# A change to a kernel

A Trainium2 kernel in Tile. Each change is traced through the code before it is run; then its result is given, and at the end why.

## The inputs

From the reference program:

~~~python
D_MODEL = 1024
BATCH = 1
SEQ = 1024
DEPTH = 1
GRID_W = 64
CTX_LEN = 256
N_MIXERS = 2
N_MOD = 6
NORM_EPS = 1e-6
NA_HEADS = 16
NA_HEAD_DIM = D_MODEL // NA_HEADS
NA_WIN_H = 8
NA_WIN_W = 16
HY_FILTER_WIDTH = 64
HY_EMB_DIM = 33
HY_BANDS = (HY_EMB_DIM - 1) // 2
HY_SHORT_WIDTH = 3
HY_DECAY_TARGET = 1e-2
HY_SHORT_DECAY_PCT = 0.3
HY_LONG_DECAY_PCT = 1.5
D_FF = 2816
FFN_CONV_WIDTH = 3
kernel_name = 'hybrid_na_hyena_diffusion_block'
~~~

The reference program's inputs, by name, type and shape:

~~~text
x: float32 [1, 1024, 1024]
c: float32 [1, 1024]
ctx: float32 [1, 256, 1024]
c_ctx: float32 [1024]
l0_w_mod: float32 [1024, 6144]
l0_b_mod: float32 [6144]
l0_norm1: float32 [1024]
l0_norm2: float32 [1024]
l0_na_w_qkv: float32 [1024, 3072]
l0_na_q_gain: float32 [64]
l0_na_k_gain: float32 [64]
l0_na_rpb: float32 [16, 15, 31]
l0_na_w_o: float32 [1024, 1024]
l0_ffn_w_up: float32 [1024, 5632]
l0_ffn_conv_w: float32 [3, 2816]
l0_ffn_conv_b: float32 [2816]
l0_ffn_w_down: float32 [2816, 1024]
l1_w_mod: float32 [1024, 6144]
l1_b_mod: float32 [6144]
l1_norm1: float32 [1024]
l1_norm2: float32 [1024]
l1_hy_w_in: float32 [1024, 3072]
l1_hy_b_in: float32 [3072]
l1_hy_short_w: float32 [3, 3072]
l1_hy_short_b: float32 [3072]
l1_hy_f_w1: float32 [33, 64]
l1_hy_f_b1: float32 [64]
l1_hy_f_w2: float32 [64, 64]
l1_hy_f_b2: float32 [64]
l1_hy_f_w3: float32 [64, 64]
l1_hy_f_b3: float32 [64]
l1_hy_f_wout: float32 [64, 2048]
l1_hy_f_freq: float32 [64]
l1_hy_d_bias: float32 [1024]
l1_hy_w_out: float32 [1024, 1024]
l1_hy_b_out: float32 [1024]
l1_ffn_w_up: float32 [1024, 5632]
l1_ffn_conv_w: float32 [3, 2816]
l1_ffn_conv_b: float32 [2816]
l1_ffn_w_down: float32 [2816, 1024]
~~~

## The kernel

This version passes the check below.

~~~python
from contextlib import ExitStack
import numpy as np
import concourse.bass as bass
import concourse.tile as tile
from concourse import mybir
from concourse.masks import make_identity
from concourse._compat import with_exitstack
F32 = mybir.dt.float32
F32R = mybir.dt.float32r
AF = mybir.ActivationFunctionType
ALU = mybir.AluOpType
AX = mybir.AxisListType
PSUM = bass.MemoryType.PSUM
DRAM = bass.MemoryType.DRAM
P = 128
D = 1024
KC = D // P
SEQ = 1024
CTX = 256
ROWS, COLS = 16, 64
NB = 8
WH, WW = 8, 16
HEADS = 16
DH = 64
NPAIR = HEADS // 2
DFF = 2816
NF = DFF // P
EPS = 1e-6
SCALE = DH ** -0.5
NT = NB + CTX // P
TORD = [NB, NB + 1] + list(range(NB))
BIG = 1e30
HALF = 512
MW = 256
AHEAD = 1
WB = 21
FT = -1
WS = 512
TP = [0, 1, 4, 5, 2, 6, 3, 7]
LORD = [0, 1, 4, 5, 2, 3, 6, 7]
GROUPS = [2, 3, 3, 3]
LA, LB = 3, 2
DA, DB = (2, 1, 7), (2, 1, 7)
UA = 6
EV, LD, NLD = 4, (0,), 4
WL = (1, 3, 5, 7)
NA = ()
WD, SQD = range(8), ()
LAG = 1
DG = (1,)
HP_ = (3, 5, 6)
RL = 6
WORD = (1, 2, 5, 6, 7, 3, 4)
DORD = (2, 1, 5, 6, 3, 7, 4)
@with_exitstack
def block_kernel(ctx, tc, x, ctxt, cc, w_mod, b_col, b_row, n1, n2, w_qkv, gains, rpb_t, mask_i, mask_r, w_o,
                 w_up, conv_w, conv_b, w_down, comb, out):
    nc = tc.nc
    PE, ACT, DVE, POOL, SP = nc.tensor, nc.scalar, nc.vector, nc.gpsimd, nc.sync
    def pool(name, bufs=1, space=None, side=None):
        kw = {}
        if space is not None:
            kw["space"] = space
        if side is not None:
            kw["side"] = side
        if space is not DRAM:
            kw["reuse_waits"] = "tile"
        return tc.tile_pool(name=name, bufs=bufs, **kw)
    def f(ap):
        return ap.bitcast(F32)
    xv = x.rearrange("(r b j) d -> b r j d", r=ROWS, b=NB, j=8)
    ov = out.rearrange("(r b j) d -> b r j d", r=ROWS, b=NB, j=8)
    const = ctx.enter_context(pool("const"))
    dram = ctx.enter_context(pool("dram", space=DRAM))
    ident = const.tile([P, P], F32, name="ident")
    make_identity(nc, ident)
    ones = const.tile([P, 1], F32, name="ones")
    POOL.memset(ones, 1.0)
    mhalf = const.tile([P, 4], F32, name="mhalf")
    POOL.memset(mhalf, -0.5)
    cc_sb = const.tile([P, KC, 2], F32, name="cc_sb")
    SP.dma_start(out=cc_sb, in_=cc)
    cs = const.tile([P, KC, 2], F32, name="cs")
    ACT.activation(cs, cc_sb, AF.Exp, scale=-1.0)
    DVE.tensor_scalar(cs, cs, 1.0, None, ALU.add)
    DVE.reciprocal(cs, cs)
    DVE.tensor_tensor(cs, cs, cc_sb, ALU.mult)
    c4 = const.tile([P, KC, 2, 2], F32R, name="c4")
    DVE.tensor_copy(c4[:, :, 0, :], cs)
    DVE.tensor_tensor(c4[:, :, 1, :], cs, f(c4[:, :, 0, :]), ALU.subtract)
    s1 = const.tile([P, KC, 2], F32, name="s1")
    b1 = const.tile([P, KC, 2], F32, name="b1")
    s2 = const.tile([P, KC], F32, name="s2")
    b2 = const.tile([P, KC], F32, name="b2")
    o_dram = dram.tile([NPAIR, P, SEQ], F32, name="o_dram")
    g_dram = dram.tile([2, D], F32, name="g_dram")
    x1_dram = dram.tile([NB, P, D], F32, name="x1_dram")
    act_dram = dram.tile([NF // 2, P, 7, HALF], F32, name="act_dram")
    big = ctx.enter_context(pool("big", side="right"))
    SLOTS = dict(gb=1, t4=2, wa=6, wx=2, r4=1, rh=4, rl=4)
    def slot(tag, name, dt=F32R, shape=(P, D)):
        return big.tile(list(shape), dt, tag=tag, bufs=SLOTS[tag], name=name)
    order = ["gb", "t4", "t4"] + ["wa"] * 6 + ["wx"] * 2 + ["r4"] + ["rh"] * 4 + ["rl"] * 4
    hth, htl = {}, {}
    for i, t in enumerate(TORD):
        hth[t] = slot(order[2 * i], f"hth{t}", shape=(P, KC, P))
        htl[t] = slot(order[2 * i + 1], f"htl{t}", shape=(P, KC, P))
    wm = w_mod.rearrange("(k p) n -> p k n", p=P)
    wpool = ExitStack()
    wsb = wpool.enter_context(pool("wsb", side="right"))
    pstack = ctx.enter_context(ExitStack())
    ps = pstack.enter_context(pool("ps", space=PSUM))
    wq = {}
    wraw = {}
    def fetch_w(p, k):
        wraw[p, k] = wsb.tile([P, 3 * P], F32, tag="w", bufs=WB, name=f"wraw{p}_{k}")
        SP.dma_start(out=wraw[p, k], in_=w_qkv[p, k])
    def prep_w(p, k, raw=None):
        if raw is None:
            raw = wraw.pop((p, k))
        wh = wsb.tile([P, 3 * P], F32R, tag="w", bufs=WB, name=f"wh{p}_{k}")
        wl = wsb.tile([P, 3 * P], F32R, tag="w", bufs=WB, name=f"wl{p}_{k}")
        if p == 0 and k in WD:
            DVE.tensor_copy(wh, raw)
        else:
            ACT.activation(wh, raw, AF.Copy)
        (DVE if p and k in WL else POOL).tensor_tensor(wl, raw, f(wh), ALU.subtract)
        wq[p, k] = (wh, wl)
    def norm_rows(t, sq, ss, sqd=False):
        if sqd:
            DVE.tensor_tensor_reduce(out=sq, in0=t, in1=t, scale=1.0, scalar=0.0, op0=ALU.mult, op1=ALU.add,
                                     accum_out=ss)
        else:
            ACT.activation(sq, t, AF.Square, accum_out=ss)
        DVE.tensor_scalar(ss, ss, 1.0 / D, EPS, ALU.mult, ALU.add)
        POOL.tensor_tensor(ss, ss, mhalf[:, 0:1], ALU.pow)
    att = ExitStack()
    sa = att.enter_context(pool("sa"))
    xin = {}
    def load_x(t):
        xt = sa.tile([P, D], F32, tag="pt", bufs=4, name=f"xt{t}")
        if t < NB:
            SP.dma_start(out=xt, in_=xv[t])
        else:
            SP.dma_start(out=xt, in_=ctxt[(t - NB) * P:(t - NB + 1) * P, :])
        xin[t] = xt
    def stats_x(t):
        ss = const.tile([P, 1], F32, tag="ss", bufs=3, name=f"ss{t}")
        norm_rows(xin[t], htl[t].rearrange("p a b -> p (a b)"), ss, t in SQD)
        DVE.tensor_scalar(xin[t], xin[t], ss, None, ALU.mult)
    def transpose_x(t):
        for g in range(2):
            pt = ps.tile([P, 4, P], F32, tag="tr", bufs=3, name=f"pt{t}_{g}")
            for k in range(4):
                PE.transpose(pt[:, k, :], xin[t][:, (4 * g + k) * P:(4 * g + k + 1) * P], ident)
            v = sa.tile([P, 4, P], F32, tag="p", bufs=4, name=f"hv{t}_{g}")
            j = 0 if t < NB else 1
            for k in range(4):
                kk = 4 * g + k
                sc, sh = s1[:, kk, j:j + 1], b1[:, kk, j:j + 1]
                if kk < EV:
                    DVE.tensor_scalar(v[:, k, :], pt[:, k, :], sc, sh, ALU.mult, ALU.add)
                else:
                    ACT.activation(v[:, k, :], pt[:, k, :], AF.Identity, bias=sh, scale=sc)
            hh = hth[t][:, 4 * g:4 * g + 4, :]
            ACT.activation(hh, v, AF.Copy)
            (DVE if g in LD or t in TORD[:NLD] else POOL).tensor_tensor(htl[t][:, 4 * g:4 * g + 4, :], v, f(hh), ALU.subtract)
    with pool("sm") as sm:
        segs = [1024, 1536, 0, 512]
        MB, PTM = 8, (8, 9, 10)
        AH = MB + len(PTM)
        mraw = {}
        def load_m(i):
            si, k2 = divmod(i, 4)
            if i in PTM:
                mraw[i] = sa.tile([P, 2, HALF], F32, tag="pt", bufs=4, name=f"mraw{i}")
            else:
                mraw[i] = sm.tile([P, 2, HALF], F32, tag="mraw", bufs=MB, name=f"mraw{i}")
            SP.dma_start(out=mraw[i], in_=wm[:, 2 * k2:2 * k2 + 2, segs[si]:segs[si] + HALF])
        def load_w(i):
            raw = sm.tile([P, 2, 3 * P], F32, tag="mraw", bufs=MB, name=f"wr0_{i}")
            SP.dma_start(out=raw, in_=w_qkv[0, 2 * i:2 * i + 2].rearrange("k p n -> p k n"))
            for k in range(2):
                prep_w(0, 2 * i + k, raw[:, k, :])
        for i in range(MB):
            load_m(i)
        load_x(TORD[0])
        for i in range(MB, AH):
            load_m(i)
        comb_sb = const.tile([4, 2], F32, name="comb_sb")
        SP.dma_start(out=comb_sb, in_=comb)
        bcol = const.tile([P, 48], F32, name="bcol")
        SP.dma_start(out=bcol, in_=b_col)
        n1c = const.tile([P, KC], F32, name="n1c")
        SP.dma_start(out=n1c, in_=n1)
        n2c = const.tile([P, KC], F32, name="n2c")
        SP.dma_start(out=n2c, in_=n2)
        gain_sb = const.tile([P, 2], F32, name="gain_sb")
        SP.dma_start(out=gain_sb, in_=gains)
        cw = const.tile([P, NF, 3], F32, name="cw")
        SP.dma_start(out=cw, in_=conv_w)
        cb = const.tile([P, NF], F32, name="cb")
        SP.dma_start(out=cb, in_=conv_b)
        qg = const.tile([P, 1], F32, name="qg")
        DVE.tensor_scalar(qg, gain_sb[:, 0:1], -SCALE, None, ALU.mult)
        kg = gain_sb[:, 1:2]
        pc = ps.tile([P, 2, KC, 2], F32, tag="po", bufs=1, name="pc")
        for si in range(4):
            pm = ps.tile([4, HALF], F32, tag="pq", bufs=2, name=f"pm{si}")
            for k2 in range(4):
                i = 4 * si + k2
                mh = sm.tile([P, 2, HALF], F32R, tag="mh", bufs=2, name=f"mh{i}")
                ml = sm.tile([P, 2, HALF], F32R, tag="ml", bufs=2, name=f"ml{i}")
                ACT.activation(mh, mraw[i], AF.Copy)
                DVE.tensor_tensor(ml, mraw[i], f(mh), ALU.subtract)
                if i + AH < 16:
                    load_m(i + AH)
                if 16 <= i + AH < 20:
                    load_w(i + AH - 16)
                if i in PTM:
                    load_x(TORD[1 + i - PTM[0]])
                for k in range(2):
                    kk = 2 * k2 + k
                    lw = c4[:, kk, :, :].rearrange("p a b -> p (a b)")
                    PE.matmul(pm, lw, mh[:, k, :], start=(kk == 0), stop=False)
                    PE.matmul(pm, lw, ml[:, k, :], start=False, stop=(kk == KC - 1))
                if i in (13, 14):
                    stats_x(TORD[i - 13])
            row = sm.tile([4, HALF], F32, tag="mrow", bufs=1, name=f"mrow{si}")
            ACT.activation(row, pm, AF.Copy)
            for k in range(4):
                PE.matmul(pc[:, si // 2, 4 * (si % 2) + k, :], row[:, k * P:(k + 1) * P], comb_sb, start=True,
                          stop=True)
            if si == 1:
                DVE.tensor_tensor(s1, pc[:, 0], bcol[:, 8:16].unsqueeze(2).broadcast_to([P, KC, 2]), ALU.add)
                DVE.scalar_tensor_tensor(s1, s1, 1.0, n1c.unsqueeze(2).broadcast_to([P, KC, 2]), ALU.add, ALU.mult)
            if si == 3:
                DVE.tensor_tensor(b1, pc[:, 1], bcol[:, 0:8].unsqueeze(2).broadcast_to([P, KC, 2]), ALU.add)
    sb = att.enter_context(pool("att"))
    mi = sb.tile([P, 3 * P], F32, name="mi")
    SP.dma_start(out=mi, in_=mask_i)
    mr = sb.tile([P, ROWS], F32, name="mr")
    SP.dma_start(out=mr, in_=mask_r)
    bias = sb.tile([P, 5, 2 * P], F32, name="bias")
    POOL.memset(bias[:, 0, :], 0.0)
    pth, ptl = [], []
    def make_pt():
        for i in range(2):
            for l in (pth, ptl):
                l.append(sa.tile([P, 6, 2, P], F32R, tag="pt", bufs=4, name=f"pt{i}_{len(ptl)}"))
                POOL.memset(f(l[i][:, 0, 1, :]), 0.0)
                POOL.memset(f(l[i][:, 3, 0, :]), 0.0)
    qd, kst, vt = {}, {}, {}
    kn = {}
    kdone = set()
    def qkv_gen(p):
        late = []
        for t in TORD:
            c0 = 0 if t < NB else P
            pq = ps.tile([P, 3 * P], F32, tag="pq", bufs=2, name=f"pq{p}_{t}")
            for k in range(KC):
                wh, wl = wq[p, k]
                PE.matmul(pq[:, c0:], hth[t][:, k, :], wh[:, c0:], start=(k == 0), stop=False)
                yield 1
                PE.matmul(pq[:, c0:], hth[t][:, k, :], wl[:, c0:], start=False, stop=False)
                yield 1
                PE.matmul(pq[:, c0:], htl[t][:, k, :], wh[:, c0:], start=False, stop=(k == KC - 1))
                if p + 1 == NPAIR and k == 0 and t in (2, 3, 4, 5):
                    wo_prep(t - 2)
                if t == TORD[FT] and k == 0 and p + 1 < NPAIR:
                    for j in range(WB - 16):
                        fetch_w(p + 1, j)
                if t == TORD[-1] and p + 1 < NPAIR:
                    prep_w(p + 1, k)
                    if k + WB - 16 < KC:
                        fetch_w(p + 1, k + WB - 16)
                yield 1
                if k == 3 and late:
                    for x in k_stack(p, late.pop()):
                        yield x
            n = (2 * P - c0) // DH
            sq = sb.tile([P, 4, DH], F32, tag="qsq", bufs=1, name=f"qsq{p}_{t}")
            ss = sb.tile([P, 4], F32, tag="qss", bufs=3, name=f"qss{p}_{t}")
            ACT.activation(sq[:, 4 - n:, :], pq[:, c0:2 * P].rearrange("p (h d) -> p h d", d=DH), AF.Square)
            DVE.tensor_reduce(ss[:, 4 - n:], sq[:, 4 - n:, :], axis=AX.X, op=ALU.add)
            DVE.tensor_scalar(ss[:, 4 - n:], ss[:, 4 - n:], 1.0 / DH, EPS, ALU.mult, ALU.add)
            POOL.tensor_tensor(ss[:, 4 - n:], ss[:, 4 - n:], mhalf[:, 4 - n:], ALU.pow)
            for h in range(2):
                v = sb.tile([P, 2, DH], F32R, tag="v", bufs=23, name=f"v{p}_{h}_{t}")
                pv = pq[:, 2 * P + h * DH:2 * P + (h + 1) * DH]
                ACT.activation(v[:, 0, :], pv, AF.Copy)
                DVE.tensor_tensor(v[:, 1, :], pv, f(v[:, 0, :]), ALU.subtract)
                vt[p, h, t] = v
                if t < NB:
                    q = sb.tile([P, 2, DH], F32, tag="q", bufs=14, name=f"q{p}_{h}_{t}")
                    DVE.tensor_tensor(q, pq[:, h * DH:(h + 1) * DH].unsqueeze(1).broadcast_to([P, 2, DH]),
                                      ss[:, h:h + 1].unsqueeze(2).broadcast_to([P, 2, DH]), ALU.mult)
                    qd[p, h, t] = q
            g, i = t // 2, t % 2
            if i == 0:
                kn[p, g] = sb.tile([P, 2, P], F32, tag="kn", bufs=2, name=f"kn{p}_{g}")
            DVE.tensor_tensor(kn[p, g][:, i, :].rearrange("p (h d) -> p h d", d=DH),
                              pq[:, P:2 * P].rearrange("p (h d) -> p h d", d=DH),
                              ss[:, 2:4].unsqueeze(2).broadcast_to([P, 2, DH]), ALU.mult)
            if t == TORD[0]:
                for h in range(2):
                    kst[p, h] = sb.tile([P, NT * P], F32R, tag="k", bufs=4, name=f"k{p}_{h}")
            if i == 1:
                late.append(g)
        for x in k_stack(p, late.pop()):
            yield x
    def k_stack(p, g):
        pt = ps.tile([P, 2, P], F32, tag="tr", bufs=3, name=f"kt{p}_{g}")
        for m in range(2):
            PE.transpose(pt[:, m, :], kn[p, g][:, m, :], ident)
        yield 2
        kdone.add((p, g))
        for h in range(2):
            a, b = h * DH, (h + 1) * DH
            o = DH - a
            ks = kst[p, h][:, g * 2 * P:(g + 1) * 2 * P].rearrange("p (m n) -> p m n", n=P)
            ACT.activation(ks[a:b], pt[a:b], AF.Copy, scale=kg[a:b])
            DVE.scalar_tensor_tensor(ks[o:o + DH], pt[a:b], kg[a:b], f(ks[a:b]), ALU.mult, ALU.subtract)
    def build_bias(hd):
        rt = sb.tile([P, 3, P], F32, tag="rpb", bufs=1, name=f"rpb{hd}")
        SP.dma_start(out=rt, in_=rpb_t[hd])
        m4 = mr.unsqueeze(2).broadcast_to([P, ROWS, 8])
        def part(i, j0):
            for j in range(2):
                POOL.tensor_tensor(bias[:, i, j * P:(j + 1) * P].rearrange("p (r c) -> p r c", c=8), m4,
                                   rt[:, j0 + j, :].rearrange("p (r c) -> p r c", c=8), ALU.subtract)
        part(3, 1)
        POOL.tensor_tensor(bias[:, 1:3, :].rearrange("p a b -> p (a b)")[:, :3 * P], mi,
                           rt.rearrange("p a b -> p (a b)"), ALU.subtract)
        part(4, 0)
    qst, pn, ctr = {}, {}, {}
    def stage_a(p, h, u):
        pt = ps.tile([P, 2, P], F32, tag="tr", bufs=3, name=f"qt{p}_{h}_{u}")
        for i in range(2):
            PE.transpose(pt[:, i, :], qd[p, h, 2 * u + i].rearrange("p a b -> p (a b)"), ident)
        qh = sb.tile([P, 2, P], F32R, tag="qh", bufs=2, name=f"qh{p}_{h}_{u}")
        ql = sb.tile([P, 2, P], F32R, tag="ql", bufs=2, name=f"ql{p}_{h}_{u}")
        ACT.activation(qh, pt, AF.Copy, scale=qg)
        DVE.scalar_tensor_tensor(ql, pt, qg, f(qh), ALU.mult, ALU.subtract)
        qst[p, h, u] = (qh, ql)
    def stage_b(p, h, t):
        qh, ql = qst[p, h, t // 2]
        lo, hi = max(t - 1, 0), min(t + 2, NB)
        nl = (hi - lo) * P
        s = ps.tile([P, 1024], F32, tag="s", bufs=1, name=f"s{p}_{h}_{t}")
        k = kst[p, h]
        for i, qq in enumerate((qh, ql)):
            PE.matmul(s[:, HALF:HALF + nl], qq[:, t % 2, :], k[:, lo * P:hi * P], start=(i == 0), stop=(i == 1))
            PE.matmul(s[:, HALF - CTX:HALF], qq[:, t % 2, :], k[:, SEQ:SEQ + CTX], start=(i == 0), stop=(i == 1))
        n = CTX + nl
        w = sa.tile([P, 640], F32, tag="p", bufs=4, name=f"p{p}_{h}_{t}")
        m = sb.tile([P, 3], F32, tag="m", bufs=4, name=f"m{p}_{h}_{t}")
        src, dst = s[:, CTX:CTX + n], w[:, :n]
        if t == 0 or t == NB - 1:
            e = 3 if t == 0 else 4
            bb = bias[:, 0:e + 1:e, :]
            src, dst = (a.rearrange("p (a b) -> p a b", b=CTX) for a in (src, dst))
        else:
            bb = bias.rearrange("p a b -> p (a b)")[:, :n]
        DVE.tensor_tensor_reduce(out=dst, in0=src, in1=bb, scale=1.0, scalar=3e38, op0=ALU.add, op1=ALU.min,
                                 accum_out=m[:, 0:1])
        ACT.activation(w[:, :n], w[:, :n], AF.Exp, bias=m[:, 0:1], scale=-1.0, accum_out=m[:, 1:2])
        DVE.reciprocal(m[:, 2:3], m[:, 1:2])
        if t in NA:
            ACT.activation(w[:, :n], w[:, :n], AF.Copy, scale=m[:, 2:3])
        else:
            POOL.tensor_tensor(w[:, :n], w[:, :n], m[:, 2:3].broadcast_to([P, n]), ALU.mult)
        pn[p, h, t] = w
    def stage_c(p, h, t):
        u, i = t // 2, t % 2
        lo, hi = max(t - 1, 0), min(t + 2, NB)
        nb = hi - lo
        b0 = lo - (2 * u - 1)
        w = pn.pop((p, h, t))
        th, tl = pth[useq_[p, h, u]], ptl[useq_[p, h, u]]
        pl = ps.tile([P, 3, P], F32, tag="tr", bufs=3, name=f"pl{p}_{h}_{t}")
        for j in range(nb):
            PE.transpose(pl[:, j, :], w[:, CTX + j * P:CTX + (j + 1) * P], ident)
        if i == 0:
            ctr[0] = ps.tile([P, 2, 2, P], F32, tag="tr", bufs=3, name=f"pc{p}_{h}_{u}")
        pc = ctr[0]
        for j in range(2):
            PE.transpose(pc[:, j, i, :], w[:, j * P:(j + 1) * P], ident)
        dh, dl = th[:, b0:b0 + nb, i, :], tl[:, b0:b0 + nb, i, :]
        ACT.activation(dh, pl[:, :nb, :], AF.Copy)
        DVE.tensor_tensor(dl, pl[:, :nb, :], f(dh), ALU.subtract)
        if i == 1:
            ACT.activation(th[:, 4:6], pc, AF.Copy)
            DVE.tensor_tensor(tl[:, 4:6], pc, f(th[:, 4:6]), ALU.subtract)
    def stage_d(p, h, u):
        th, tl = pth[useq_[p, h, u]], ptl[useq_[p, h, u]]
        po = ps.tile([P, 2 * P], F32, tag="po", bufs=1, name=f"po{p}_{h}_{u}")
        blks = [(j, 2 * u - 1 + j) for j in range(4) if 0 <= 2 * u - 1 + j < NB] + [(4, NB), (5, NB + 1)]
        for m, (j, kb) in enumerate(blks):
            v = vt[p, h, kb].rearrange("p a b -> p (a b)")
            PE.matmul(po, v, th[:, j].rearrange("p a b -> p (a b)"), start=(m == 0), stop=False)
            PE.matmul(po, v, tl[:, j].rearrange("p a b -> p (a b)"), start=False, stop=(m == len(blks) - 1))
        a, b = h * DH, (h + 1) * DH
        o = DH - a
        tmp = sb.tile([P, 2 * P], F32, tag="ot", bufs=1, name=f"ot{p}_{h}_{u}")
        res = sb.tile([P, 2 * P], F32, tag="or", bufs=2, name=f"or{p}_{h}_{u}")
        ACT.activation(tmp[a:b], po[o:o + DH], AF.Copy)
        DVE.tensor_tensor(res[a:b], po[a:b], tmp[a:b], ALU.add)
        SP.dma_start(out=o_dram[p, a:b, u * 2 * P:(u + 1) * 2 * P], in_=res[a:b])
    def mod_gen():
        order = [2, 3, 4, 5]
        for sgi in order:
            for hf in range(D // MW):
                s0 = sgi * D + hf * MW
                acc = sb.tile([P, MW], F32, tag="macc", bufs=1, name=f"macc{s0}")
                for k in range(KC):
                    raw = sb.tile([P, MW], F32, tag="mraw", bufs=2, name=f"mr{s0}_{k}")
                    SP.dma_start(out=raw, in_=wm[:, k, s0:s0 + MW])
                    if k == 0:
                        DVE.tensor_scalar(acc, raw, cs[:, k, 0:1], None, ALU.mult)
                    else:
                        DVE.scalar_tensor_tensor(acc, raw, cs[:, k, 0:1], acc, ALU.mult, ALU.add)
                    yield
                nk = MW // P
                if sgi in (2, 5):
                    pm = ps.tile([P, MW], F32, tag="tr", bufs=3, name=f"pmr{s0}")
                    br = sb.tile([1, MW], F32, tag="or", bufs=2, name=f"br{s0}")
                    SP.dma_start(out=br, in_=b_row[:, s0:s0 + MW])
                    PE.matmul(pm[0:1, :], ones, acc, start=True, stop=True)
                    DVE.tensor_tensor(br, pm[0:1, :], br, ALU.add)
                    gi = 0 if sgi == 2 else 1
                    SP.dma_start(out=g_dram[gi:gi + 1, hf * MW:(hf + 1) * MW], in_=br)
                else:
                    pm = ps.tile([P, nk], F32, tag="tr", bufs=3, name=f"pmc{s0}")
                    for k in range(nk):
                        PE.matmul(pm[:, k:k + 1], acc[:, k * P:(k + 1) * P], ones, start=True, stop=True)
                    dst = (b2 if sgi == 3 else s2)[:, nk * hf:nk * (hf + 1)]
                    DVE.tensor_tensor(dst, pm, bcol[:, sgi * 8 + nk * hf:sgi * 8 + nk * (hf + 1)], ALU.add)
                    if sgi == 4:
                        DVE.scalar_tensor_tensor(dst, dst, 1.0, n2c[:, nk * hf:nk * (hf + 1)], ALU.add, ALU.mult)
                yield
    xpool = ctx.enter_context(ExitStack())
    x1, wo, g1b, xsb = {}, [], [], []
    HP = NPAIR // 2
    def wo_prep(p):
        if not g1b:
            g1b.append(slot("gb", "g1b", F32))
            SP.dma_start(out=g1b[0], in_=g_dram[0:1, :].broadcast_to([P, D]))
        raw = slot("t4", f"wor{p}", F32)
        SP.dma_start(out=raw, in_=w_o[p * P:(p + 1) * P, :])
        lo, hi = slice(0, WS), slice(WS, D)
        DVE.tensor_tensor(raw[:, lo], raw[:, lo], g1b[0][:, lo], ALU.mult)
        POOL.tensor_tensor(raw[:, hi], raw[:, hi], g1b[0][:, hi], ALU.mult)
        wh = slot(("wa" if p < HP - 1 else "wx") if p < HP else "rh", f"woh{p}")
        wl = slot(("wa" if p < HP - 1 else "wx") if p < HP else "rl", f"wol{p}")
        ACT.activation(wh, raw, AF.Copy)
        DVE.tensor_tensor(wl[:, lo], raw[:, lo], f(wh[:, lo]), ALU.subtract)
        POOL.tensor_tensor(wl[:, hi], raw[:, hi], f(wh[:, hi]), ALU.subtract)
        wo.append((wh, wl))
    def wo_part(t, half):
        raw = slot("r4", f"oraw{half}_{t}", F32, (P, HP, P))
        SP.dma_start(out=raw, in_=o_dram[half * HP:(half + 1) * HP, :, t * P:(t + 1) * P].rearrange("a p n -> p a n"))
        ohl = slot("t4", f"ohl{half}_{t}", shape=(P, 2, HP, P))
        oh, ol = ohl[:, 0], ohl[:, 1]
        ACT.activation(oh, raw, AF.Copy)
        (POOL if half else DVE).tensor_tensor(ol, raw, f(oh), ALU.subtract)
        for hf in range(2):
            c = slice(hf * HALF, (hf + 1) * HALF)
            py = ps.tile([P, HALF], F32, tag="pq", bufs=2, name=f"py{half}_{t}_{hf}")
            for i in range(HP):
                wh, wl = wo[half * HP + i]
                PE.matmul(py, oh[:, i, :], wh[:, c], start=(i == 0), stop=False)
                PE.matmul(py, oh[:, i, :], wl[:, c], start=False, stop=False)
                PE.matmul(py, ol[:, i, :], wh[:, c], start=False, stop=(i == HP - 1))
            DVE.tensor_tensor(x1[t][:, c], py, x1[t][:, c], ALU.add)
    def wo_first():
        wpool.close()
        xsb.append(xpool.enter_context(pool("xsb", side="right")))
        x1.update((t, xsb[0].tile([P, D], F32, tag="x1", bufs=NB, name=f"x1_{t}")) for t in TP)
        for i, t in enumerate(TP):
            SP.dma_start(out=x1[t], in_=xv[t])
            wo_part(t, 0)
            if i < HP:
                wo_prep(HP + i)
            yield 20
    steps = [(p, h, t) for p in range(NPAIR) for h in range(2) for t in range(NB)]
    steps[-NB:] = [(NPAIR - 1, 1, t) for t in LORD]
    useq_ = {}
    for p, h, t in steps:
        useq_.setdefault((p, h, t // 2), len(useq_) % 2)
    mg = mod_gen()
    fill = qkv_gen(0)
    stats_x(TORD[2])
    for i, t in enumerate(TORD):
        transpose_x(t)
        if i + 4 < NT:
            load_x(TORD[i + 4])
        if i + 3 < NT:
            stats_x(TORD[i + 3])
        if i >= AHEAD:
            while (0, 1, TORD[i - AHEAD]) not in vt:
                next(fill)
    make_pt()
    def filler(n):
        while n > 0:
            c = next(fill, None)
            if c is None:
                return
            n -= c
    def need(p, h, t):
        while (p, h, min(t + 1, NB - 1)) not in vt or (p, min(t + 1, NB - 1) // 2) not in kdone:
            filler(1)
    build_bias(0)
    need(0, 0, 1)
    stage_a(0, 0, 0)
    ns = len(steps)
    for si in range(ns + 4):
        if si < ns:
            p, h, t = steps[si]
            need(p, h, t)
            if h == 0 and t == 5:
                filler(10 ** 6)
                fill = qkv_gen(p + 1) if p + 1 < NPAIR else wo_first()
            stage_b(p, h, t)
            if si % NB == NB - 1 and 2 * p + h + 1 < HEADS:
                build_bias(2 * p + h + 1)
        if si + 1 < ns and steps[si + 1][2] % 2 == 0:
            p, h, t = steps[si + 1]
            need(p, h, t)
            stage_a(p, h, t // 2)
        filler(6)
        if 0 <= si - 2 < ns:
            stage_c(*steps[si - 2])
        filler(5)
        if 0 <= si - 3 < ns and steps[si - 3][2] % 2 == 1:
            p, h, t = steps[si - 3]
            stage_d(p, h, t // 2)
        filler(5)
        next(mg, None)
        if si % 4:
            next(mg, None)
    for _ in mg:
        pass
    filler(10 ** 6)
    att.close()
    ff = ctx.enter_context(ExitStack())
    usb = ff.enter_context(pool("ffn"))
    BT = {}
    btags = ["bA"] * 12 + ["bB"] * 10 + ["wa"] * 6
    for i, op in enumerate(WORD):
        for j in range(4):
            tag = btags[4 * i + j]
            hl, kk = ("h", "l")[j // 2], j % 2
            if tag == "wa":
                BT[op, hl, kk] = slot(tag, f"b{op}{hl}{kk}", shape=(P, 2, HALF))
            else:
                BT[op, hl, kk] = usb.tile([P, 2, HALF], F32R, tag=tag, bufs=12 if tag == "bA" else 10,
                                          name=f"b{op}{hl}{kk}")
    def h2_tile(t):
        SP.dma_start(out=x1_dram[t], in_=x1[t])
        xn = slot("wx", f"xn{t}", F32)
        ss = const.tile([P, 1], F32, tag="ss", bufs=3, name=f"ss2{t}")
        norm_rows(x1[t], xn, ss)
        DVE.tensor_scalar(xn, x1[t], ss, None, ALU.mult)
        v = x1[t].rearrange("p (k n) -> p k n", n=P)
        for g in range(2):
            pt = ps.tile([P, 4, P], F32, tag="tr", bufs=3, name=f"pt2{t}_{g}")
            for k in range(4):
                PE.transpose(pt[:, k, :], xn[:, (4 * g + k) * P:(4 * g + k + 1) * P], ident)
            for k in range(4):
                kk = 4 * g + k
                if g == 0:
                    DVE.tensor_scalar(v[:, kk, :], pt[:, k, :], s2[:, kk:kk + 1], b2[:, kk:kk + 1], ALU.mult, ALU.add)
                else:
                    ACT.activation(v[:, kk, :], pt[:, k, :], AF.Identity, bias=b2[:, kk:kk + 1],
                                   scale=s2[:, kk:kk + 1])
        return v
    def split_b(op, m, src):
        c = slice(m * P, (m + 1) * P)
        for kk in range(2):
            h, l = BT[op, "h", kk][:, :, c], BT[op, "l", kk][:, :, c]
            r = src[:, 2 * kk:2 * kk + 2, :]
            ACT.activation(h, r, AF.Copy)
            (POOL if op in HP_ else DVE).tensor_tensor(l, r, f(h), ALU.subtract)
    NP2 = NF // 2
    lo_, hi_ = slice(0, HALF), slice(HALF, SEQ)
    uraw, uop = {}, {}
    parts = [(i, part) for i in range(NP2) for part in (1, 0)]
    useq = [(0, 1, 1), (0, 1, 2), (0, 0, 1), (0, 0, 2)] + [(0, part, op) for part in (1, 0) for op in WORD[2:]]
    useq += [(i, part, op) for i, part in parts[2:] for op in WORD]
    cnt = [0]
    def xslot(name, dt=F32, shape=(P, 2, HALF)):
        return xsb[0].tile(list(shape), dt, tag="x1", bufs=NB, name=name)
    uld = {}
    def load_up(i, part, m):
        if (i, part, m) not in uld:
            n = f"ur{i}_{part}_{m}"
            r = uld[i, part, m] = slot("gb", n, F32, (P, 2, HALF)) if (i, part, m) == (0, 0, 0) else xslot(n)
            SP.dma_start(out=r, in_=w_up[part, 2 * i + m].rearrange("p (a k) n -> p a (k n)", a=2))
        return uld[i, part, m]
    def raw_up(i, part):
        r = [load_up(i, part, m) for m in range(2)] + [xslot(f"ur{i}_{part}_2")]
        a11, a12, a21, a22, t1, t2 = (r[m // 2][:, m % 2] for m in range(6))
        DVE.tensor_tensor(t1, a21, a22, ALU.add)
        DVE.tensor_tensor(a21, a11, a21, ALU.subtract)
        DVE.tensor_tensor(t2, t1, a11, ALU.subtract)
        uraw[i, part] = {1: a11, 2: a12, 6: t2, 5: t1, 7: a21, 3: a12, 4: a22}
    def prep_up(i, part, op):
        if (i, part) == (0, 1) and op in (1, 2):
            s = xslot(f"u{i}_{part}_{op}", F32R)
        else:
            s = slot(("rh", "rl")[cnt[0] % 2], f"u{i}_{part}_{op}", shape=(P, 2, HALF))
            cnt[0] += 1
        r = uraw[i, part]
        if op == 3:
            DVE.tensor_tensor(r[3], r[2], r[6], ALU.subtract)
        ACT.activation(s[:, 0], r[op], AF.Copy)
        POOL.tensor_tensor(s[:, 1], r[op], f(s[:, 0]), ALU.subtract)
        uop[i, part, op] = s
        if op == 4 and parts.index((i, part)) + 2 < len(parts):
            raw_up(*parts[parts.index((i, part)) + 2])
    vv = {}
    def combine(t):
        if t < 4:
            split_b(1, t, vv[t][:, :4])
            split_b(2, t, vv[t][:, 4:])
        else:
            m = t - 4
            b11, b21, b12, b22 = vv[m][:, :4], vv[m][:, 4:], vv[t][:, :4], vv[t][:, 4:]
            split_b(3, m, b22)
            if m == 3:
                w = [slot("wx", f"w{i}", F32) for i in range(2)]
                t3, t1, t2, t4 = (w[i // 2].rearrange("p (k n) -> p k n", n=P)[:, 4 * (i % 2):4 * (i % 2) + 4]
                                  for i in range(4))
            else:
                t3, t1, t2, t4 = b22, b12, b11, b21
            e = DVE if m == 3 else POOL
            e.tensor_tensor(t3, b22, b12, ALU.subtract)
            DVE.tensor_tensor(t1, b12, b11, ALU.subtract)
            e.tensor_tensor(t2, t3, b11, ALU.add)
            DVE.tensor_tensor(t4, b21, t2, ALU.subtract)
            split_b(7, m, t3)
            split_b(5, m, t1)
            split_b(6, m, t2)
            split_b(4, m, t4)
            if t == 5:
                raw_up(0, 1)
                prep_up(0, 1, 1)
            if t == 6:
                prep_up(0, 1, 2)
    load_up(0, 0, 0)
    for n, t in enumerate(TP):
        wo_part(t, 1)
        vv[t] = h2_tile(t)
        if n >= LAG:
            combine(TP[n - LAG])
    for n in range(NB - LAG, NB):
        combine(TP[n])
    raw_up(0, 0)
    tmp00 = xslot("tmp0_0")
    def up_mm(s, op, bank, start):
        w = s.rearrange("p a (k n) -> p a k n", n=P)
        for k in range(4):
            bh, bl = (BT[op, hl, k // 2][:, k % 2, :] for hl in ("h", "l"))
            for n, (a, b) in enumerate(((w[:, 0, k], bh), (w[:, 0, k], bl), (w[:, 1, k], bh))):
                PE.matmul(bank, a, b, start=(start and k == 0 and n == 0), stop=(k == 3 and n == 2),
                          skip_group_check=True)
    def up_part(i, part, res):
        if part:
            x, y, z = (ps.tile([P, HALF], F32, tag="tr", bufs=3, name=f"pg{i}_{j}") for j in range(3))
        else:
            x, y, z = (ps.tile([P, HALF], F32, tag=tg, bufs=n, name=f"pa{i}_{j}")
                       for j, (tg, n) in enumerate((("pq", 2), ("pq", 2), ("po", 1))))
        tmp = tmp00 if (i, part) == (0, 0) else slot("r4", f"tmp{i}_{part}", F32, (P, 2, HALF))
        u2, p5 = tmp[:, 0], tmp[:, 1]
        p1 = res[0][:, lo_] if part else p5
        if (i, part) == (0, 0):
            p1 = late_p1
        w = sw[:, lo_ if part else hi_]
        def put(row, c, bank, other, tmp):
            o = res[row][:, c]
            if part:
                DVE.tensor_tensor(o, bank, other, ALU.add)
                return
            DVE.tensor_tensor(tmp, bank, other, ALU.add)
            if (i, row) == (0, 0) and c is lo_:
                late.append((o, tmp))
            else:
                DVE.tensor_tensor(o, tmp, o, ALU.mult)
        for op in WORD:
            bank = {1: x, 6: x, 2: z, 5: y, 3: y, 7: w, 4: w}[op]
            up_mm(uop.pop((i, part, op)), op, bank, op in (1, 2, 5, 7))
            if op in (1, 6, 5):
                ACT.activation({1: p1, 6: u2, 5: p5}[op], bank, AF.Copy)
            if op == 7:
                DVE.tensor_tensor(p5, bank, p5, ALU.add)
            if op in (2, 7, 3, 4):
                put(*{2: (0, lo_, z, p1, p1), 7: (1, hi_, u2, p5, p5), 3: (0, hi_, y, u2, p5),
                      4: (1, lo_, w, u2, u2)}[op])
            yield
    def conv(fc, g, y):
        ACT.activation(y, g, AF.Identity, bias=cb[:, fc:fc + 1], scale=cw[:, fc, 1:2])
        y8, g8 = (a.rearrange("p (m j) -> p m j", j=8) for a in (y, g))
        w0, w2 = cw[:, fc, 0:1], cw[:, fc, 2:3]
        R = ROWS
        def tap(o, i, w):
            DVE.scalar_tensor_tensor(o, i, w, o, ALU.mult, ALU.add)
        tap(y8[:, :, 1:], g8[:, :, :7], w0)
        tap(y8[:, R:, 0:1], g8[:, :-R, 7:8], w0)
        tap(y8[:, 1:R, 0:1], g8[:, (NB - 1) * R:NB * R - 1, 7:8], w0)
        tap(y8[:, :, :7], g8[:, :, 1:], w2)
        tap(y8[:, :-R, 7:8], g8[:, R:, 0:1], w2)
        tap(y8[:, (NB - 1) * R:NB * R - 1, 7:8], g8[:, 1:R, 0:1], w2)
        ACT.activation(y, y, AF.Gelu)
    AI = {1: 0, 2: 1, 4: 2, 5: 3, 6: 4, 7: 5, 3: 6}
    def finish(i, y):
        SP.dma_start(out=act_dram[i, :, 0, :], in_=y[0][:, lo_])
        SP.dma_start(out=act_dram[i, :, 1:3, :], in_=y[1].rearrange("p (a b) -> p a b", b=HALF))
        sa_ = slot("wx", f"sa{i}", F32, (P, 2, HALF))
        sb_ = slot("wx", f"sb{i}", F32, (P, 2, HALF))
        DVE.tensor_tensor(sa_[:, 0], y[0][:, hi_], y[1][:, hi_], ALU.add)
        DVE.tensor_tensor(sa_[:, 1], sa_[:, 0], y[0][:, lo_], ALU.subtract)
        DVE.tensor_tensor(sb_[:, 0], y[0][:, lo_], y[0][:, hi_], ALU.subtract)
        DVE.tensor_tensor(sb_[:, 1], y[1][:, lo_], sa_[:, 1], ALU.subtract)
        SP.dma_start(out=act_dram[i, :, 3:5, :], in_=sa_)
        SP.dma_start(out=act_dram[i, :, 5:7, :], in_=sb_)
    sw = ps.tile([P, SEQ], F32, tag="s", bufs=1, name="sw")
    late_p1 = usb.tile([P, HALF], F32, name="late_p1")
    nprep, gens, g, y, late = 2, {}, {}, {}, []
    for k, (i, part, op) in enumerate(useq):
        while nprep < min(k + 1 + UA, len(useq)):
            prep_up(*useq[nprep])
            nprep += 1
        if (i, part) not in gens:
            if part:
                g[i] = [slot("wx", f"g{i}_{m}", F32) for m in range(2)]
                y[i] = [slot("t4", f"y{i}_{m}", F32) for m in range(2)]
            gens[i, part] = up_part(i, part, g[i] if part else y[i])
        next(gens[i, part])
        if op == WORD[-1]:
            if part:
                for m in range(2):
                    conv(2 * i + m, g[i][m], y[i][m])
                for o, p in late:
                    DVE.tensor_tensor(o, p, o, ALU.mult)
                late.clear()
            else:
                finish(i, y[i])
                if i == 0:
                    g2b = slot("gb", "g2b", F32)
                    SP.dma_start(out=g2b, in_=g_dram[1:2, :].broadcast_to([P, D]))
    xt = ps.tile([P, 2, HALF], F32, tag="s", bufs=1, name="dx")
    tr = [ps.tile([P, HALF], F32, tag="tr", bufs=3, name=f"dtr{j}") for j in range(3)]
    pq = [ps.tile([P, HALF], F32, tag="pq", bufs=2, name=f"dpq{j}") for j in range(2)]
    po = ps.tile([P, HALF], F32, tag="po", bufs=1, name="dpo")
    X = [tr[0], tr[1], tr[2], xt[:, 0]]
    Y = [pq[0], pq[1], po, xt[:, 1]]
    acc = []
    groups, c0 = [], 0
    for n in GROUPS:
        groups.append(list(range(c0, c0 + n)))
        c0 += n
    seq = [(n, op) for n in range(len(groups)) for op in DORD]
    raws, opa, opb = {}, {}, {}
    rt = [0]
    def load_raw(c):
        for m in range(2):
            if rt[0] % 14 < 8:
                r = xsb[0].tile([P, D], F32, tag="x1", bufs=NB, name=f"dr{c}_{m}")
            else:
                r = slot("wa", f"dr{c}_{m}", F32)
            rt[0] += 1
            fc = 2 * c + m
            SP.dma_start(out=r, in_=w_down[fc * P:(fc + 1) * P, :])
            (DVE if m in DG else POOL).tensor_tensor(r, r, g2b, ALU.mult)
            raws[c, m] = r
    def prep_a(q):
        n, op = seq[q]
        for c in groups[n]:
            s = usb.tile([P, 2, HALF], F32R, tag="bA", bufs=12, name=f"da{c}_{op}")
            SP.dma_start(out=f(s[:, 1]), in_=act_dram[c, :, AI[op], :])
            ACT.activation(s[:, 0], f(s[:, 1]), AF.Copy)
            (DVE if op in DA else POOL).tensor_tensor(s[:, 1], f(s[:, 1]), f(s[:, 0]), ALU.subtract)
            opa[op, c] = s
    def prep_b(q):
        n, op = seq[q]
        if q == 0:
            for c in groups[0]:
                load_raw(c)
        if op == RL and n + 1 < len(groups):
            for c in groups[n + 1]:
                load_raw(c)
        for c in groups[n]:
            s = usb.tile([P, 2, HALF], F32R, tag="bB", bufs=10, name=f"db{c}_{op}")
            r0, r1 = raws[c, 0], raws[c, 1]
            b11, b12, b21, b22 = r0[:, lo_], r0[:, hi_], r1[:, lo_], r1[:, hi_]
            if op == 5:
                DVE.tensor_tensor(b12, b12, b11, ALU.subtract)
            if op == 6:
                DVE.tensor_tensor(b12, b22, b12, ALU.subtract)
            if op == 7:
                DVE.tensor_tensor(b22, b12, b11, ALU.subtract)
            if op == 4:
                DVE.tensor_tensor(b21, b21, b12, ALU.subtract)
            src = {2: b21, 1: b11, 5: b12, 6: b12, 3: b22, 7: b22, 4: b21}[op]
            ACT.activation(s[:, 0], src, AF.Copy)
            (DVE if op in DB else POOL).tensor_tensor(s[:, 1], src, f(s[:, 0]), ALU.subtract)
            opb[op, c] = s
    def down_mm(q):
        n, op = seq[q]
        start, cs_, bank = op in (2, 1, 5), groups[n], (Y if op in (2, 5, 3) else X)
        row, col = {2: (0, 0), 1: (0, 0), 5: (1, 1), 6: (0, 1), 3: (0, 1), 7: (1, 1), 4: (1, 0)}[op]
        last = n == len(groups) - 1
        for j in range(4):
            o = bank[j]
            for ci, c in enumerate(cs_):
                a, b = opa[op, c], opb[op, c]
                ah, al = (a[:, i, j * P:(j + 1) * P] for i in range(2))
                PE.matmul(o, ah, b[:, 0], start=(start and ci == 0), stop=False, skip_group_check=True)
                PE.matmul(o, ah, b[:, 1], start=False, stop=False, skip_group_check=True)
                PE.matmul(o, al, b[:, 0], start=False, stop=(ci == len(cs_) - 1), skip_group_check=True)
            t = j + 4 * row
            d = acc[t][:, col * HALF:(col + 1) * HALF]
            DVE.tensor_tensor(d, o, d, ALU.add)
            if last and op in (1, 3, 7, 4):
                SP.dma_start(out=ov[t, :, :, col * HALF:(col + 1) * HALF], in_=d)
    for q in range(LB):
        prep_b(q)
    for q in range(LA):
        prep_a(q)
    for t in range(NB):
        a_ = slot(("rh", "rl")[t % 2], f"acc{t}", F32)
        SP.dma_start(out=a_, in_=x1_dram[t])
        acc.append(a_)
    for q in range(len(seq)):
        if q + LB < len(seq):
            prep_b(q + LB)
        if q + LA < len(seq):
            prep_a(q + LA)
        down_mm(q)
def kernel(**inputs):
    import concourse.bacc as _bacc
    from concourse.bass_utils import run_bass_kernel_spmd as _run
    g = {k: np.asarray(v) for k, v in inputs.items()}
    ca = np.ascontiguousarray
    def col(v):
        return ca(v.reshape(-1, P).T)
    r, j = np.meshgrid(np.arange(ROWS), np.arange(8), indexing="ij")
    r, j = r.reshape(-1), j.reshape(-1)
    dr = r[None, :] - r[:, None]
    dc = np.stack([8 * b + j[None, :] - j[:, None] for b in (-1, 0, 1)], 1)
    r0 = np.clip(r - WH // 2, 0, ROWS - WH)
    okr = (np.arange(ROWS)[None, :] >= r0[:, None]) & (np.arange(ROWS)[None, :] < r0[:, None] + WH)
    okc = (dc >= -(WW // 2)) & (dc < WW // 2)
    ok = okr[:, r][:, None, :] & okc
    mask_i = np.where(ok, 0.0, BIG).astype(np.float32).reshape(P, 3 * P)
    mask_r = np.where(okr, 0.0, BIG).astype(np.float32)
    ir = np.clip(dr + WH - 1, 0, 2 * WH - 2)[:, None, :]
    ic = np.clip(dc + WW - 1, 0, 2 * WW - 2)
    rpb_t = ca(g["l0_na_rpb"][:, ir, ic])
    wq = g["l0_na_w_qkv"].reshape(KC, P, 3, NPAIR, P).transpose(3, 0, 1, 2, 4).reshape(NPAIR, KC, P, 3 * P)
    wu = g["l0_ffn_w_up"].reshape(KC, P, 2, NF, P).transpose(2, 3, 1, 0, 4)
    cc = np.stack([g["c"].reshape(-1), g["c_ctx"].reshape(-1)], -1).reshape(KC, P, 2).transpose(1, 0, 2)
    gains = np.stack([np.tile(g["l0_na_q_gain"], 2), np.tile(g["l0_na_k_gain"], 2)], -1)
    arrays = dict(
        x=g["x"].reshape(SEQ, D), ctxt=g["ctx"].reshape(CTX, D), cc=cc, w_mod=g["l0_w_mod"],
        b_col=col(g["l0_b_mod"]), b_row=g["l0_b_mod"].reshape(1, -1), n1=col(g["l0_norm1"]), n2=col(g["l0_norm2"]),
        w_qkv=wq, gains=gains, rpb_t=rpb_t, mask_i=mask_i, mask_r=mask_r, w_o=g["l0_na_w_o"], w_up=wu,
        conv_w=g["l0_ffn_conv_w"].reshape(3, NF, P).transpose(2, 1, 0), conv_b=col(g["l0_ffn_conv_b"]),
        w_down=g["l0_ffn_w_down"], comb=np.array([[1, 0], [0, 1], [1, 0], [0, 1]], np.float32))
    nc = _bacc.Bacc("TRN2", target_bir_lowering=False, num_devices=1)
    feeds, args = {}, {}
    for name, a in arrays.items():
        feeds[f"in_{name}_dram"] = ca(a)
        args[name] = nc.dram_tensor(f"in_{name}_dram", a.shape, mybir.dt.from_np(a.dtype), kind="ExternalInput").ap()
    args["out"] = nc.dram_tensor("out_0_dram", (SEQ, D), F32, kind="ExternalOutput").ap()
    with tile.TileContext(nc, schedule_with_timeline_sim=True) as tc:
        block_kernel(tc, **args)
    r = _run(nc, [feeds], core_ids=[0])
    return r.results[0]["out_0_dram"].reshape(1, SEQ, D)
~~~

## The check

Each version is built for the chip and then run in the instruction-level simulator with its race detector on. The run must end, and the outputs must be finite and agree with the reference within bounds. A version can fail by a data race, a semaphore race, a deadlock, NaN or inf, wrong values, a read of memory that it has not written, or a refusal by the build. The simulator fills memory that was never written with NaN and refuses most reads of bytes that still belong to an earlier tile. Tile gives a tile its slot at its first write; tiles of one tag take their slots in the order in which the code first writes them, while other ready work may be reordered; a deadlock over slots is found when the kernel is built.

## Change 1, to the kernel above

~~~diff
--- before.py
+++ after.py
@@ -772,7 +772,6 @@
             rt[0] += 1
             fc = 2 * c + m
             SP.dma_start(out=r, in_=w_down[fc * P:(fc + 1) * P, :])
-            (DVE if m in DG else POOL).tensor_tensor(r, r, g2b, ALU.mult)
             raws[c, m] = r
     def prep_a(q):
         n, op = seq[q]
@@ -820,23 +819,42 @@
                 PE.matmul(o, ah, b[:, 1], start=False, stop=False, skip_group_check=True)
                 PE.matmul(o, al, b[:, 0], start=False, stop=(ci == len(cs_) - 1), skip_group_check=True)
             t = j + 4 * row
-            d = acc[t][:, col * HALF:(col + 1) * HALF]
-            DVE.tensor_tensor(d, o, d, ALU.add)
-            if last and op in (1, 3, 7, 4):
-                SP.dma_start(out=ov[t, :, :, col * HALF:(col + 1) * HALF], in_=d)
+            c = slice(col * HALF, (col + 1) * HALF)
+            d = acc[t][:, c]
+            if n == 0 and op in (2, 5, 6, 4):
+                ACT.activation(d, o, AF.Copy)
+            elif last and op in (1, 3, 7, 4):
+                DVE.tensor_tensor(gt[j % 2], o, g2b[:, c], ALU.mult)
+                DVE.tensor_tensor(d, gt[j % 2], d, ALU.add)
+                SP.dma_start(out=ov[t, :, :, c], in_=d)
+            else:
+                DVE.tensor_tensor(d, o, d, ALU.add)
+            if PRE.get((n, op)) == (row, col):
+                POOL.tensor_tensor(d, d, g2b[:, c], ALU.mult)
+                POOL.tensor_tensor(d, d, x1r[t][:, c], ALU.add)
+    NG = len(GROUPS) - 1
+    PRE = {(NG, 2): (0, 0), (NG, 6): (0, 1), (NG, 5): (1, 1), (NG - 1, 4): (1, 0)}
+    x1r = {}
+    def load_x1():
+        for t in range(NB):
+            x1r[t] = slot("wa", f"x1r{t}", F32) if t < 6 else xsb[0].tile([P, D], F32, tag="x1", bufs=NB,
+                                                                          name=f"x1r{t}")
+            SP.dma_start(out=x1r[t], in_=x1_dram[t])
     for q in range(LB):
         prep_b(q)
     for q in range(LA):
         prep_a(q)
     for t in range(NB):
-        a_ = slot(("rh", "rl")[t % 2], f"acc{t}", F32)
-        SP.dma_start(out=a_, in_=x1_dram[t])
-        acc.append(a_)
+        acc.append(slot(("rh", "rl")[t % 2], f"acc{t}", F32))
+    g_ = slot("r4", "gt", F32, (P, 2, HALF))
+    gt = [g_[:, i] for i in range(2)]
     for q in range(len(seq)):
         if q + LB < len(seq):
             prep_b(q + LB)
         if q + LA < len(seq):
             prep_a(q + LA)
+        if seq[q] == (NG - 1, DORD[-1]):
+            load_x1()
         down_mm(q)
 def kernel(**inputs):
     import concourse.bacc as _bacc
~~~

### Trace

1. The hunks in order.
 - `load_raw`: the in-place product of each raw `w_down` tile (tags `x1`, `wa`) with `g2b` is removed.
 - `down_mm`: `c` becomes a column slice. Group 0 writes `acc` by an ACT copy from PSUM for ops 2, 5, 6, 4. The last group multiplies `o` by `g2b` into `gt` and adds. `PRE` adds two POOL operations on `acc`.
 - `NG`, `PRE`, `x1r` and `load_x1` are new: six tiles of tag `wa`, two of tag `x1`, filled from `x1_dram`.
 - Setup: `acc` tiles (`rh`, `rl`) lose their DMA from `x1_dram`. `gt` is two halves of one `r4` tile.
 - Main loop: `load_x1()` is called before `down_mm` where `seq[q] == (NG - 1, DORD[-1])`.

2. Removed product. Before, B·diag(g2) was fed to the matmuls and `acc` started at x1. Now A·B is accumulated and scaling comes at the end. Scaling is per output column, so it commutes with the sum over rows, and the seven-product scheme yields A·B for unscaled B. The removed instruction was also the first reader of each raw DMA. The next readers are `ACT.activation(s[:, 0], src, AF.Copy)`, the subtract, and the in-place DVE updates; each names `raws[c, m]`, so Tile orders it behind the DMA itself. `DG` is merely unused.

3. Is every quadrant of `acc` written before it is added to? `DORD = (2, 1, 5, 6, 3, 7, 4)`. In group 0, op 2 copies (0,0) and op 1 then adds to it; op 5 copies (1,1); op 6 copies (0,1); op 3 adds to (0,1); op 7 adds to (1,1); op 4 copies (1,0). Each quadrant's first op is in `op in (2, 5, 6, 4)` and every other op comes later. With j = 0..3, row 0 covers t 0..3 and row 1 covers t 4..7, so all 16 halves get written. No half is read before its copy.

4. Middle trip: n = 1, op 7. `PRE.get((1, 7))` is None, which never equals (1, 1); the else branch adds as before. n = 2, op 4: else adds (1,0), then `PRE[(2, 4)] == (1, 0)` scales it by g2 and adds x1. The only later contribution to (1,0) is n = 3, op 4.

5. Last group, NG = 3.
 - Op 2 adds to (0,0), then PRE scales; op 1 finishes with `gt = o*g2`, add, store.
 - Op 5 adds to (1,1) and PRE scales it; op 7 finishes.
 - Op 6 adds to (0,1), PRE scales; op 3 finishes.
 - Op 4 finishes (1,0), scaled back at q = 20.
 Each quadrant is scaled exactly once, receives x1 once, and has exactly one later term, itself scaled. The slice `g2b[:, c]` has the same `c` as `d`. Values are x1 + g2·(A·B) everywhere.

6. Could the name `c` break the loop? Inside `down_mm`, `for ci, c in enumerate(cs_)` rebinds it to a chunk before each `opa[op, c]`, and the slice is set only after that loop; the next j starts the loop anew. The `ah, al` generator is unpacked at once. `gt`, `PRE`, `x1r`, `load_x1` are assigned before the first `down_mm(0)`. `g2b` was set after the first `finish`.

7. Slots for `x1r`. Raw counts: group 0 takes rt 0–3, group 1 takes 4–9, group 2 takes 10–15, group 3 takes 16–21. With `rt[0] % 14 < 8`, tag `wa` holds rt 8–13 (c = 4, 5, 6) and tag `x1` holds rt 0–7, 14, 15, 16–21. Group 3 thus occupies six `x1` slots and rt 14, 15 (c = 7) the other two. Does anything live still need those two, or the six `wa` slots? Group 2's last use is `prep_b(20)`, emitted in trip q = 18; group 1's was `prep_b(13)`. `load_x1` is emitted in trip 20, and group 3's raws in `prep_b(17)`, trip 15, already before it. Six `wa` and two `x1` slots therefore come free from instructions earlier in the code.

8. Cycle through the SP queue? The x1r DMAs wait for the reads in `prep_b(20)`. Those need `bB` slots released by matmuls of earlier q, whose `act_dram` loads sit earlier on SP: `prep_a(23)` is the latest load before `load_x1` and waits at most for `down_mm(19)`. The POOL operations of PRE at q = 20 wait for x1r; POOL work that `prep_b(20)` needs precedes them. No instruction of `load_x1` depends on something emitted after it, so no ring forms.

9. ACT copy in group 0: it waits for `down_mm(q)`, whose operands are prepared by ACT instructions emitted earlier (`prep_b(q)`, `prep_a(q)`). For q = 0, `prep_b(0..2)` take six of ten `bB` and `prep_a(0..3)` take eight of twelve `bA`, so nothing ahead of the copy needs a matmul later than it. Closed.

10. `acc` slots: first write moved from DMA to the copies, order t = 0..3 at op 2, 4..7 at op 5, i.e. rh 0, 2, 4, 6 and rl 1, 3, 5, 7. Four slots each, and earlier tenants are up-projection operands whose matmuls all precede. No tenant follows. `gt`: `r4` has one slot; its former tenant `tmp10_0` ends in the last `up_part`, and gt is first written at q = 22. The tile is 4 KiB per partition, as `tmp` is, so no pool grows.

11. Operand rules. PRE runs on POOL with `d`, `g2b`, `x1r`, all SBUF; the Trainium skill says GpSimd cannot touch PSUM, and `o` is not among them. `DVE.tensor_tensor(gt[j % 2], o, g2b[:, c], ALU.mult)` has one PSUM input, within the one-PSUM-input limit. ACT reading PSUM into fp32 SBUF is allowed. Shapes are all [128, 512].

12. Ordering. POOL writes `d`, then DVE reads it in the finishing op: a cross-engine pair on one tile, which Tile gives a semaphore. `gt[j % 2]` is rewritten at j + 2, after the add that read it on the same engine, tracked through the tile. PSUM: in group 0 ACT replaces DVE as reader for ops 2, 5, 6, 4; the next write into X or Y comes an op or more later and Tile serializes same-bank pairs of two engines within a tensor, including the two banks of `dx`. Mid-accumulation reads (op 1 before op 6) occurred already, and a synchronised read there is permitted by the Trainium skill. `x1_dram` is a Tile DRAM tile written in `h2_tile`, so the later load waits on that store.

13. `g2b` now lives to the end. Tag `gb` has one slot; nothing allocates `gb` after it, and its DMA is emitted at i = 0 of the up-projection.

14. Weighing: no fault stands. The riskiest new access is `x1r` in borrowed `wa` and `x1` slots; it is closed by `prep_b(20)` standing two trips before `load_x1()`. The next is the first-touch copy, closed by `op in (2, 5, 6, 4)` matching `DORD`. The forecast is that the version passes.

Verdict before the run: it passes the check (chance of passing: 91 in 100).

### Result

The version passed the check. It also gave the right result on a Trainium2 chip.

## Why change 1 passed

A near version deadlocked:

~~~text
DeadlockException: Deadlock detected!
Tile gt_13589 (needed by I-14965, InstTensorTensor from kernel.py::827) is waiting for a slot of tag 'r4' of pool 'big' (bufs=1); all of that tag's slots are held by gt_13588.
Tile da8_4_15073 (needed by I-15074, InstDMACopy from kernel.py::780) is waiting for a slot of tag 'bA' of pool 'ffn' (bufs=12); all of that tag's slots are held by da10_3_14940, da10_5_14780, da10_6_14868, da10_7_15009, da8_3_14932, da8_5_14772, da8_6_14860, da8_7_15001, da9_3_14936, da9_5_14776, da9_6_14864, da9_7_15005.
[cut]
~~~

From that version to this one:

~~~diff
--- before.py
+++ after.py
@@ -847,5 +847,6 @@
     for t in range(NB):
         acc.append(slot(("rh", "rl")[t % 2], f"acc{t}", F32))
-    gt = [slot("r4", "gt", F32, (P, 2, HALF))[:, i] for i in range(2)]
+    g_ = slot("r4", "gt", F32, (P, 2, HALF))
+    gt = [g_[:, i] for i in range(2)]
     for q in range(len(seq)):
         if q + LB < len(seq):
~~~

The easiest place to break was the scratch pair `gt`, taken from tag `r4`, which `SLOTS` gives one slot. The line that keeps it right is `g_ = slot("r4", "gt", F32, (P, 2, HALF))`: one tile, with `gt[0]` and `gt[1]` as its two halves.

The near version called `slot("r4", ...)` once per list element, so two tiles shared one slot. In `down_mm`, `gt[j % 2]` alternates: j = 0 and 2 use the first, j = 1 and 3 the second. The second tile's first write, at j = 1, needs the slot while the first tile is still to be used at j = 2 and by later finishing ops. The message names this: `gt_13589`, needed by an InstTensorTensor, waits for tag `r4` with `bufs=1`, held by `gt_13588`. The `bA` wait of `da8_4_15073` (op 4 of the last group) is likely a consequence of it.

The rule, from the task's terms, `SLOTS` and the message, is that a tile takes a slot at its first write and keeps it through its last use. The former tenant `tmp10_0` ends in the last `up_part`, before `gt` is first written at q = 22. The arithmetic also holds: each quadrant is scaled by `g2b` once.

The trace in hindsight. Step 10 decided it: one `r4` slot, one `gt` tile, the earlier tenant finished. Step 1 had read the tile rightly as "two halves of one `r4` tile". Recounted: raws 8 to 13 on `wa`, 14 to 21 filling the eight `x1` slots; `prep_b(20)` in trip 18 against `load_x1()` in trip 20; `prep_a(23)` needing `bA` slots from q = 19 or earlier. Step 14 ranked `x1r` as the riskiest access, while the near run shows `r4` to be tighter. The pass settles, for the build and simulator, the doubts about borrowed `wa` and `x1` slots, the first-touch copies and the PRE ordering; the separate chip run gave the right result.

To carry over. When a change takes alternating scratch buffers from a pool tag, count the `slot` calls against that tag's `bufs`: two tiles used in turn need two slots, while two halves of one tile need one.
